# Decoder layer with mLSTM, sliding-window attention and a routed expert MLP

A Trainium2 kernel in raw Bass, and a series of changes to it. Each change is traced through the code, then its result is given.

The kernel gives each engine its own program and orders the programs only by semaphore counts. The first part streams projection weights through a ring of slots and computes the mLSTM and attention parts into `mix`. A loop over five row tiles then normalizes each group, transposes it, projects it, applies a layer norm to `X` and computes router logits, passing each tile between gpsimd, scalar, tensor and vector engines. The expert part runs 32 blocks plus up to 16 overflow blocks: each gathers up to 128 token rows into `xg`, multiplies them by 12 streamed weight chunks, scales the product into `ysb` and scatters it to `y_dram`. At the end the sync engine loads the four expert rows of each token, and the gpsimd and vector engines sum them with the residual for the last layer norm.

## The inputs

The reference program's inputs, by name, type and shape:

~~~text
x_prompt: float32 [1, 512, 1024]
x_sample: float32 [8, 1, 1024]
cache_swa_k: float32 [1, 8, 128, 2, 64]
cache_swa_v: float32 [1, 8, 128, 2, 64]
state_mlstm_C: float32 [1, 8, 4, 128, 128]
state_mlstm_n: float32 [1, 8, 4, 128]
state_mlstm_m: float32 [1, 8, 4]
meta_tokens: float32 [16, 1024]
rel_bias: float32 [32, 8]
w_in: float32 [1, 1024, 2824]
b_igate: float32 [1, 4]
b_fgate: float32 [1, 4]
attn_sinks: float32 [1, 8]
g_mlstm_out: float32 [1, 512]
g_attn_out: float32 [1, 512]
w_out: float32 [1, 1024, 1024]
ln1_g: float32 [1, 1024]
ln1_b: float32 [1, 1024]
w_router: float32 [1, 1024, 32]
b_router: float32 [1, 32]
w_moe1: float32 [1, 32, 1024, 2048]
b_moe1: float32 [1, 32, 2048]
w_moe2: float32 [1, 32, 1024, 1024]
b_moe2: float32 [1, 32, 1024]
ln2_g: float32 [1, 1024]
ln2_b: float32 [1, 1024]
~~~

## The kernel

This version passes the check below. Parts that the changes do not touch are left out, as marked.

~~~python
from contextlib import ExitStack
import numpy as np
import concourse.bass as bass
from concourse import mybir
ALU = mybir.AluOpType
ACT = mybir.ActivationFunctionType
F32 = mybir.dt.float32
I32 = mybir.dt.int32
U32 = mybir.dt.uint32
AX = mybir.AxisListType.X
P = 128
D = 1024
KT = D // P
SEQ, NS, NM = 512, 8, 16
NT = SEQ // P
META = 32
SM = META + NM
COLS = SEQ + SM
H, DV = 4, 128
HA, G, HD = 8, 4, 64
NB, B8 = 8, 8
E, TOPK = 32, 4
BLK = P
OVER = 16
NTOK = SEQ + NS
ALPHA = 2.0 ** 0.25
EPS = 1e-5
LIMIT, SWI = 7.0, 1.702
NEG = -1e30
BIG = 4096.0
CH = 256
RELW = 384
RING = 12
STREAM = 6
SLOT = [3, 4, 5, 0, 1, 2, 6, 7, 8, 9, 10, 11]
CHUNKS = [("o", 1536), ("o", 1792), ("kv", 2568), ("v", 1024), ("v", 1280), ("k", 512), ("k", 768),
          ("q", 0), ("q", 256), ("a", 2056), ("a", 2056)]
def small(tt):
    return tt == NT
def rows_of(tt):
    return SM if small(tt) else P
def cols_of(tt):
    return slice(P * tt, P * tt + rows_of(tt))
# ... lines 44 to 63 left out
PLAN = projection_plan()
BANKS_A = 6
def stream_incs(s):
    return 64 if s < len(CHUNKS) and CHUNKS[s][0] == "a" else 16
def streamed(s):
    return sum(stream_incs(t) for t in range(s % STREAM, s + 1, STREAM))
N_STREAM = len(CHUNKS) + 4
BEFORE = [sum(stream_incs(t) for t in range(s, N_STREAM, STREAM)) if s < STREAM else 0 for s in range(RING)]
def chunk_units(c):
    kind = CHUNKS[c][0]
    last = (kind, c, NT) if kind in ("o", "kv", "v") else (kind, 2 * c + 1, 1)
    return unit_index(*last) + 1
def emptied(n, engine):
    return sum(u[3] == engine for u in PLAN[:n])
def unit_index(*key):
    return [u[:3] for u in PLAN].index(key)
class Chain:
    def __init__(self, eng, sem):
        self.eng, self.sem, self.count, self.base, self.start, self.per_round = eng, sem, {}, {}, {}, {}
    def __call__(self, ins, sem=None, wait=True):
        s = self.sem if sem is None else sem
        self.count[s.name] = self.count.get(s.name, 0) + 1
        ins.then_inc(s, 1)
        if wait:
            self.eng.wait_ge(s, self.base.get(s.name, 0) + self.count[s.name])
    def loop(self, per_round):
        self.start = {s.name: self.count.get(s.name, 0) for s, _ in per_round}
        self.per_round = {s.name: n for s, n in per_round}
    def start_round(self, rnd):
        self.count = dict(self.start)
        self.base = {k: rnd * n for k, n in self.per_round.items()}
    def end_round(self):
        assert self.count == {k: self.start[k] + n for k, n in self.per_round.items()}, (self.count, self.start)
def decoder_layer(nc, x_prompt, x_sample, cache_k, cache_v, st_C, st_n, st_m, meta, rel_bias, w_in, b_ig, b_fg,
# ... lines 98 to 100 left out
    x1_dram = nc.dram_tensor("x1_rows", (NTOK, D), F32).ap()
    y_dram = nc.dram_tensor("expert_rows", (NTOK * TOPK, D), F32).ap()
    band_dram = nc.dram_tensor("relative_bias_band", (HA, P, 2 * P), F32).ap()
# ... lines 104 to 107 left out
    with ctx:
        def sb(name, n, dt=F32):
            return ctx.enter_context(nc.sbuf_tensor(name, [P, n], dt))
        def sem(name):
            return ctx.enter_context(nc.semaphore(name))
        ring = ctx.enter_context(nc.sbuf_tensor("ring", [P, RING, 2048], F32))
        X = ctx.enter_context(nc.sbuf_tensor("X", [P, NT + 1, D], F32))
        mix = ctx.enter_context(nc.sbuf_tensor("mix", [P, NT + 1, D], F32))
        xT_t = sb("xT", KT * COLS)
        qmT = ctx.enter_context(nc.sbuf_tensor("qmT", [P, H, COLS], F32))
        kmT = ctx.enter_context(nc.sbuf_tensor("kmT", [P, H, COLS], F32))
        kn = ctx.enter_context(nc.sbuf_tensor("kn", [P, NT + 1, 512], F32))
        vaug = ctx.enter_context(nc.sbuf_tensor("vaug", [P, NT + 1, H * (DV + 1)], F32))
        kva = ctx.enter_context(nc.sbuf_tensor("kva", [P, NT + 1, CH], F32))
        kaT = sb("kaT", COLS)
        cst = ctx.enter_context(nc.sbuf_tensor("cst", [P, 4, P], F32))
        ident, strict, causal, ones = (cst[:, i, :] for i in range(4))
        GC = ctx.enter_context(nc.sbuf_tensor("GC", [P, NT + 1, 68], F32))
        sm_t = sb("smalls", 1120)
        small_at = [0]
        def sml(n, rows=P):
            a = small_at[0]
            small_at[0] += n
            assert small_at[0] <= 1120
            return sm_t[0:rows, a:a + n]
        def chunk(s):
            return ring[:, s, :].rearrange("p (k n) -> p k n", k=KT)
        def rowpair(s):
            return ring[:, s, :].rearrange("p (k n) -> p k n", k=2)
# ... lines 137 to 144 left out
        ST = ring[0:68, 10, 1024:1024 + COLS]
# ... lines 146 to 148 left out
        WV, CT, NUM = (ring[:, 11, 516 * i:516 * (i + 1)].rearrange("p (h c) -> p h c", h=H) for i in range(3))
# ... lines 150 to 178 left out
        RK = vf[:, 1728:1888].rearrange("p (t e) -> p t e", e=E)
        SEL = vf[:, 1888:2048].rearrange("p (t e) -> p t e", e=E)
        LG = vf[:, 2048:2208].rearrange("p (t e) -> p t e", e=E)
        GT_ = vf[:, 2208:2368].rearrange("p (t e) -> p t e", e=E)
        OH = xT_t[:, 0:640].rearrange("p (t k e) -> p t k e", k=TOPK, e=E)
        OG = xT_t[:, 640:1280].rearrange("p (t k e) -> p t k e", k=TOPK, e=E)
# ... lines 185 to 189 left out
        GTT = ring[0:E, 5, 0:NTOK]
# ... lines 191 to 215 left out
        NUMS = sml(32).rearrange("p (b h) -> p b h", h=H)
# ... lines 217 to 244 left out
        tabi = ctx.enter_context(nc.sbuf_tensor("tabi", [1, 4 * 49 + 4], I32))
        tab = tabi[:, 0:196].rearrange("p (j c) -> p j c", c=4)
        PS = ctx.enter_context(nc.psum_tensor("PS", [P, 8, 512], F32))
        def bank(i):
            return PS[:, i, :]
        def heads(b0):
            return PS[:, b0:b0 + 2, :].rearrange("p b (h c) -> p (b h) c", c=256)[:, :, 0:DV + 1]
        cst_in, rel_in, relw_out, band_in, wg_in, gb_in = (sem(n) for n in ("cst_in", "rel_in", "relw_out", "band_in", "wg_in", "gb_in"))
# ... lines 253 to 264 left out
        rms_pow, rms_scaled, mt_mm, mt_cp, op_mm, ln_stat = (sem(n) for n in ("rms_pow", "rms_scaled", "mt_mm", "mt_cp", "op_mm", "ln_stat"))
        ln_pow, ln_nb, ln_norm, x1_done, x1_mm, x1_cp = (sem(n) for n in ("ln_pow", "ln_nb", "ln_norm", "x1_done", "x1_mm", "x1_cp"))
        lg_mm, lg_done, b1_mm, b1_cp, iota_done, top_done = (sem(n) for n in ("lg_mm", "lg_done", "b1_mm", "b1_cp", "iota_done", "top_done"))
        gexp_done, sel_ready, rank_mm, tab_ready, p_ready, idx_mm = (sem(n) for n in ("gexp_done", "sel_ready", "rank_mm", "tab_ready", "p_ready", "idx_mm"))
        idx_ready, xg_in, xt_mm, xt_ready, chunk_used, h_read = (sem(n) for n in ("idx_ready", "xg_in", "xt_mm", "xt_ready", "chunk_used", "h_read"))
        g_ready, sig_ready, a_ready, y_read, y_out, cur_ready = (sem(n) for n in ("g_ready", "sig_ready", "a_ready", "y_read", "y_out", "cur_ready"))
        psum_clean, gt_mm, gt_cp, b2_mm, y_half, f_stat = (sem(n) for n in ("psum_clean", "gt_mm", "gt_cp", "b2_mm", "y_half", "f_stat"))
        f_pow, f_nb, f_norm, f_done, yt_used, f_chain = (sem(n) for n in ("f_pow", "f_nb", "f_norm", "f_done", "yt_used", "f_chain"))
        sync_steps, pool_steps = sem("sync_steps"), sem("pool_steps")
        x_in = [sem(f"x_in{i}") for i in range(NT + 1)]
        slot_in = [sem(f"slot_in{i}") for i in range(RING)]
        yt_in = [sem("yt_in0"), sem("yt_in1")]
        fin_out = [sem("fin_out0"), sem("fin_out1")]
        block = ctx.enter_context(nc.Block())
        def moe_landed(c, j):
            return j * 16 + (BEFORE[SLOT[c]] + 16)
        @block.sync
        def _(sp):
# ... lines 283 to 287 left out
            for s, (kind, col) in enumerate(CHUNKS):
                if s >= STREAM:
                    sp.wait_ge(unit_mm, chunk_units(s - STREAM))
                if kind != "a":
                    sp.dma_start(chunk(s % STREAM), w_in_v[:, :, col:col + CH]).then_inc(slot_in[s % STREAM], 16)
                else:
                    first = 2 * (s - len(CHUNKS) + 2)
# ... lines 295 to 303 left out
            def load_chunk(e, c):
                s = SLOT[c]
                if c < 8:
                    sp.dma_start(chunk(s), w1[0, bass.ds(e, 1), :, CH * c:CH * c + CH].rearrange(
                        "e (k p) n -> p (e k) n", p=P)).then_inc(slot_in[s], 16)
                else:
                    d = c - 8
                    sp.dma_start(rowpair(s), w2[0, bass.ds(e, 1), 2 * P * d:2 * P * d + 2 * P, :].rearrange(
                        "e (k p) n -> p (e k) n", p=P)).then_inc(slot_in[s], 16)
# ... lines 313 to 331 left out
                with sp.If(q < n_over):
                    e = sp.value_load(tab[0:1, bass.ds(q + E, 1), 0], min_val=0, max_val=E - 1)
                    for c in range(12):
                        sp.wait_ge(chunk_used, q * 12 + (E * 12 + c - 11))
                        load_chunk(e, c)
            blocks = n_over + E
            sp.wait_ge(y_out, blocks * 16 + 16)
            sp.sem_inc(sync_steps, 1)
            sp.wait_ge(chunk_used, blocks * 12)
            sp.sem_inc(sync_steps, 1)
            sp.wait_ge(xg_in, blocks * 16 + 16)
            sp.wait_ge(shift_out, 32)
            yv = y_dram.rearrange("(t k) n -> t k n", k=TOPK)
            sp.dma_start(b2sb, b2.rearrange("o e n -> (o e) n")).then_inc(b2_in, 16)
            def load_rows(tt):
                r = NS if small(tt) else P
                sp.dma_start(Yt[tt % 2][0:r], yv[P * tt:P * tt + r]).then_inc(yt_in[tt % 2], 16)
# ... lines 349 to 360 left out
            sp.wait_ge(fin_out[1], 32)
        @block.gpsimd
        def _(pool):
            link = Chain(pool, pool_chain)
            dma = pool.dma_start
            dma(cst[:, 0:4, :], consts.rearrange("p (i n) -> p i n", i=4)).then_inc(cst_in, 16)
            dma(nxt[0:1, 3:4], consts[0:1, 0:1]).then_inc(y_out, 16)
            dma(rel_c, rel_consts).then_inc(rel_in, 16)
            dma(relt, rel_bias).then_inc(rel_in, 16)
            with nc.allow_non_contiguous_dma(reason="a few small columns"):
                dma(wgs, w_in_v[:, :, 2048:2056]).then_inc(wg_in, 16)
                dma(big_b[0:4, :], b_ig.rearrange("o h -> h o")).then_inc(gb_in, 16)
                dma(bf_b[32:36, :], b_fg.rearrange("o h -> h o")).then_inc(gb_in, 16)
                dma(gcol[:, 0:4], g_m.rearrange("o (c p) -> p (o c)", p=P)).then_inc(gb_in, 16)
                dma(gcol[:, 4:8], g_a.rearrange("o (c p) -> p (o c)", p=P)).then_inc(gb_in, 16)
                dma(sinkb, bass.AP(sinks.tensor, 0, [[0, P], [1, HA]])).then_inc(gb_in, 16)
                for kv in range(2):
                    for b in range(NS):
                        r0 = 32 * kv + G * b
                        dma(sks[r0:r0 + G, 0:1], bass.AP(sinks.tensor, G * kv, [[1, G], [1, 1]])).then_inc(gb_in, 16)
            dma(sm_st, st_m.rearrange("o b h -> (o b) h")).then_inc(sm_in, 16)
            dma(nsb, st_n.rearrange("o b h d -> (o b) (h d)")).then_inc(sn_in, 16)
# ... lines 383 to 387 left out
            dma(vs_out[0, :, 0:P - 1].rearrange("b k h d -> b k (h d)"),
                cache_v[0, :, 1:P].rearrange("b k h d -> b k (h d)")).then_inc(shift_out, 16)
            pool.wait_ge(rel_done, 1)
            dma(band_dram, bass.AP(relx.tensor, relx.offset + P - 1, [list(relx.ap[0]), [-1, P], [1, 2 * P]])).then_inc(relw_out, 16)
            pool.wait_ge(unit_dve, emptied(unit_index("kv", 2, NT) + 1, "dve"))
            for b in range(NS):
                dma(cK[P - 1:P, b, :], kva[b:b + 1, NT, 0:P]).then_inc(cnew_in, 16)
# ... lines 395 to 398 left out
            dma(vp_out[0, 0].rearrange("k h d -> k (h d)"), kva[:, NT - 1, P:2 * P]).then_inc(state_out, 16)
            pool.wait_ge(gate_rows, 1)
            dma(mp_out.rearrange("o b h -> h (o b)"), ST[64:68, SEQ - 1:SEQ]).then_inc(state_out, 16)
            pool.wait_ge(unit_mm, chunk_units(len(CHUNKS) - 1))
            pool.wait_ge(relw_out, 16)
            dma(band, band_dram.rearrange("h r c -> r h c")).then_inc(band_in, 16)
            for kv in range(2):
# ... lines 406 to 408 left out
            dma(wr, w_router.rearrange("o (k p) n -> p (o k) n", p=P)).then_inc(router_in, 16)
            dma(br, bass.AP(b_router.tensor, 0, [[0, P], [1, E]])).then_inc(router_in, 16)
            pool.wait_ge(s_gates, 1)
            dma(ms_out.rearrange("o b h -> (o b) h"), smt).then_inc(state_out, 16)
            pool.wait_ge(fin_copied, 1)
            dma(Cp_out.rearrange("o b h v d -> v (o b h) d"), WV.rearrange("p h c -> p (h c)")[:, 0:512].rearrange(
                "p (h d) -> p h d", h=H)).then_inc(prompt_C_out, 16)
            dma(np_out.rearrange("o b h d -> (o b h) d"), nfin).then_inc(prompt_C_out, 16)
            pool.wait_ge(s_hdone, 1)
            dma(ns_out.rearrange("o b h d -> (o b) (h d)"), nsb).then_inc(ns_done, 16)
            dma(Cs_out.rearrange("o b h v d -> v (o b h) d"), Cst).then_inc(state_out, 16)
            dma(lng, bass.AP(ln1_g.tensor, 0, [[0, P], [1, D]])).then_inc(ln_in, 16)
            dma(lnb, bass.AP(ln1_b.tensor, 0, [[0, P], [1, D]])).then_inc(ln_in, 16)
            dma(b1rows, b1.rearrange("o e n -> (o e) n")).then_inc(b1_in, 16)
            nc.gpsimd.memset(powc, -0.5).then_inc(pool_chain, 1)
            link.count[pool_chain.name] = 1
            nc.gpsimd.iota(iota, [[1, 768]], base=0, channel_multiplier=0, allow_small_or_imprecise_dtypes=True)
            nc.gpsimd.iota(tokid, [[P, NT + 1]], base=0, channel_multiplier=1,
                           allow_small_or_imprecise_dtypes=True).then_inc(iota_done, 1)
            for tt in range(NT + 1):
                r = NS if small(tt) else P
                pool.wait_ge(sq_done, tt + 1)
                link(nc.gpsimd.tensor_scalar(rs2[0:r], ss2[0:r], 1.0 / 512, EPS, ALU.mult, ALU.add))
                nc.gpsimd.tensor_tensor(rs2[0:r], rs2[0:r], powc[0:r, 0:2], ALU.pow).then_inc(rms_pow, 1)
                pool.wait_ge(ln_stat, tt + 1)
                link(nc.gpsimd.tensor_scalar(rstd[0:r], bag[0:r, 1:2], 1.0, EPS, ALU.mult, ALU.add))
                nc.gpsimd.tensor_tensor(rstd[0:r], rstd[0:r], powc[0:r, 0:1], ALU.pow).then_inc(ln_pow, 1)
                pool.wait_ge(x1_done, tt + 1)
                dma(x1_dram[P * tt:P * tt + r, :], X[0:r, tt, :]).then_inc(x1_out, 16)
            dma(lng, bass.AP(ln2_g.tensor, 0, [[0, P], [1, D]])).then_inc(ln2_in, 16)
            dma(lnb, bass.AP(ln2_b.tensor, 0, [[0, P], [1, D]])).then_inc(ln2_in, 16)
            def gather(j):
                pool.wait_ge(idx_ready, j + 1)
                if not isinstance(j, int) or j > 0:
                    pool.wait_ge(xt_mm, j)
                pool.sem_inc(pool_steps, 1)
                nc.gpsimd.indirect_dma_start(out=xg, out_offset=None, in_=x1_dram, in_offset=bass.IndirectOffsetOnAxis(
                    ap=nxi[:, 0:1].bitcast(U32), axis=0)).then_inc(xg_in, 16)
            def scatter(j):
                pool.wait_ge(y_read, j + 2)
                pool.sem_inc(pool_steps, 1)
                nc.gpsimd.indirect_dma_start(out=y_dram, out_offset=bass.IndirectOffsetOnAxis(
                    ap=cui[:, 1:2].bitcast(U32), axis=0), in_=ysb, in_offset=None,
                    bounds_check=NTOK * TOPK - 1, oob_is_err=False).then_inc(y_out, 16)
            pool.wait_ge(x1_out, 16 * (NT + 1))
            gather(0)
            with pool.Fori(0, E) as j:
# ... lines 456 to 462 left out
            for tt in range(NT + 1):
                r = NS if small(tt) else P
                Y = Yt[tt % 2]
                pool.wait_ge(yt_in[tt % 2], 16 * (tt // 2 + 1))
                nc.gpsimd.tensor_tensor(Y[0:r, 2, :], Y[0:r, 2, :], Y[0:r, 3, :], ALU.add).then_inc(y_half, 1)
                pool.wait_ge(f_stat, tt + 1)
                link(nc.gpsimd.tensor_scalar(rstd[0:r], bag[0:r, 1:2], 1.0, EPS, ALU.mult, ALU.add))
                nc.gpsimd.tensor_tensor(rstd[0:r], rstd[0:r], powc[0:r, 0:1], ALU.pow).then_inc(f_pow, 1)
        @block.scalar
        def _(act):
# ... lines 473 to 528 left out
            for n in range(NT):
# ... lines 530 to 534 left out
                for half in range(2):
                    act.wait_ge(at_tr, 2 * n + half + 1)
                    kk = 8 * half
                    v = PS[:, 4 + 2 * half:6 + 2 * half, :].rearrange("p b (k q) -> p (b k) q", q=P)
                    if n == 0:
                        nc.scalar.copy(PTa[0:SM, kk:kk + 8:2, :], v[0:SM, 0::2, :])
                        nc.scalar.copy(PTa[:, kk + 1:kk + 8:2, :], v[:, 1::2, :]).then_inc(at_pt, 1)
                    else:
                        nc.scalar.copy(PTa[:, kk:kk + 8, :], v).then_inc(at_pt, 1)
            act.wait_ge(at_out, NT)
            act.wait_ge(s_att, 1)
            for tt in range(NT + 1):
                r = NS if small(tt) else P
                for g in range(2):
                    ins = nc.scalar.activation(xsq[0:r, :], mix[0:r, tt, 512 * g:512 * g + 512], ACT.Square,
                                               accum_out=ss2[0:r, g:g + 1])
                    link(ins) if g == 0 else ins.then_inc(sq_done, 1)
                act.wait_ge(rms_pow, tt + 1)
                nc.scalar.mul(mix[0:r, tt, 0:512], mix[0:r, tt, 0:512], rs2[0:r, 0:1])
                nc.scalar.mul(mix[0:r, tt, 512:1024], mix[0:r, tt, 512:1024], rs2[0:r, 1:2]).then_inc(rms_scaled, 1)
                act.wait_ge(ln_nb, tt + 1)
                nc.scalar.activation(X[0:r, tt, :], X[0:r, tt, :], ACT.Identity, bias=nbias[0:r, :],
                                     scale=rstd[0:r, :]).then_inc(ln_norm, 1)
            act.wait_ge(top_done, 1)
            for tt in range(NT + 1):
                r = NS if small(tt) else P
                ins = nc.scalar.activation(gat[0:r, tt, :], top8[0:r, tt, 0:TOPK], ACT.Exp, bias=ntop[0:r, tt:tt + 1],
                                           accum_out=gsum[0:r, tt:tt + 1])
            ins.then_inc(gexp_done, 1)
            act.wait_ge(tab_ready, 1)
            act.sem_inc(y_read, 1)
            def expert_block(j):
                for i in range(4):
                    act.wait_ge(g_ready, j * 4 + (i + 1))
                    nc.scalar.activation(sg, gt, ACT.Sigmoid, scale=SWI).then_inc(sig_ready, 1)
                act.wait_ge(chunk_used, j * 12 + 12)
                act.wait_ge(cur_ready, j + 1)
                act.wait_ge(y_out, j * 16 + 16)
                for half in range(2):
                    ins = nc.scalar.mul(ysb[:, 512 * half:512 * half + 512], bank(4 + half), cur[:, 2:3])
                ins.then_inc(y_read, 1)
            with act.Fori(0, E) as j:
                expert_block(j)
            n_over = act.value_load(tabi[0:1, 196:197], min_val=0, max_val=OVER)
# ... lines 579 to 587 left out
        def _(pe):
            mm, tr = nc.tensor.matmul, nc.tensor.transpose
            def emptied_unit(*key):
                u = unit_index(*key)
                who = PLAN[u][3]
                pe.wait_ge(unit_act if who == "act" else unit_dve, emptied(u + 1, who))
            pe.wait_ge(cst_in, 16)
            pe.wait_ge(rel_in, 32)
            mm(bank(7)[0:HA, 0:RELW], relt, rel_c[:, 0:RELW], start=True, stop=True).then_inc(rel_mm, 1)
            for u, (kind, a, b, who) in enumerate(PLAN):
                dst = bank(u % BANKS_A)
# ... lines 599 to 601 left out
                if kind == "x":
                    if b == 0:
                        pe.wait_ge(x_in[a], 32 if small(a) else 16)
                    r = rows_of(a)
                    for k in range(4):
# ... lines 607 to 667 left out
            def new_state(n, k_rows, wv):
                pe.wait_ge(wv_ready, n)
                for h in range(H):
                    ins = mm(heads(4)[:, h, :], k_rows[:, DV * h:DV * h + DV], wv[:, h, :], start=True, stop=True)
                ins.then_inc(state_mm, 1)
# ... lines 673 to 686 left out
            for h in range(H):
                tr(bank(0)[:, DV * h:DV * h + DV], CT[:, h, 0:DV], ident)
            tr(bank(1)[0:H, 0:P], CT[:, :, DV], ident).then_inc(fin_mm, 1)
            pe.wait_ge(s_sel, 1)
            mm(bank(6)[:, 0:NS * H], ones[0:NS, :], Asel.rearrange("p b h -> p (b h)"), start=True, stop=True).then_inc(s_amm, 1)
            pe.wait_ge(fin_copied, 1)
            for b in range(NS):
# ... lines 694 to 696 left out
                for h in range(H):
                    mm(bank(b % 2)[:, DV * h:DV * h + DV], vm[:, DV * h:DV * h + DV], kn[0:NS, NT, DV * h:DV * h + DV],
                       start=True, stop=True)
                mm(bank(2 + b % 2), ident[0:NS, b:b + 1].to_broadcast([NS, P]), qs, start=True, stop=True).then_inc(s_outer, 1)
            pe.wait_ge(s_num, NS)
            for h in range(H):
# ... lines 703 to 716 left out
            pe.wait_ge(ss_cp, 1)
            tr(bank(4)[0:64, 0:P], STs, ident).then_inc(st_mm, 1)
            pe.wait_ge(s_pn, 1)
            tr(bank(5)[:, 0:64], SEx, ident[0:64, 0:64]).then_inc(sp_mm, 1)
            pe.wait_ge(sp_cp, 1)
            pe.wait_ge(cv_in, 16)
# ... lines 723 to 763 left out
                    prev = kva[0:k0, NT if n == 0 else n - 1, v]
                    dst = bank(0)[:, HD * h:HD * h + HD]
                    mm(dst, PTa[0:k0, 2 * h, :], prev, start=True, stop=False)
                    ins = mm(dst, PTa[:, 2 * h + 1, :], kva[:, n, v], start=False, stop=True)
                ins.then_inc(at_pv, 1)
            pe.wait_ge(at_out, NT)
            for tt in range(NT + 1):
                r = NS if small(tt) else P
                pe.wait_ge(rms_scaled, tt + 1)
                if tt:
                    pe.wait_ge(mt_cp, tt)
                for k in range(KT):
                    ins = tr(bank(k // 4)[:, P * (k % 4):P * (k % 4) + r], mix[0:r, tt, P * k:P * k + P], ident[0:r, 0:r])
                ins.then_inc(mt_mm, 1)
                pe.wait_ge(mt_cp, tt + 1)
                if tt:
                    pe.wait_ge(ln_stat, tt)
                for half in range(2):
                    for k in range(KT):
                        s = len(CHUNKS) + k // 2
                        if tt == 0 and half == 0 and k % 2 == 0:
                            pe.wait_ge(slot_in[s % STREAM], streamed(s))
                        ins = mm(bank(2 + half)[0:r, :], mixT[tt % 2][:, k, 0:r],
                                 rowpair(s % STREAM)[:, k % 2, 512 * half:512 * half + 512],
                                 start=(k == 0), stop=(k == KT - 1))
                ins.then_inc(op_mm, 1)
                pe.wait_ge(x1_done, tt + 1)
                if tt:
                    pe.wait_ge(x1_cp, tt)
                for k in range(KT):
                    ins = tr(bank(4 + k // 4)[:, P * (k % 4):P * (k % 4) + r], X[0:r, tt, P * k:P * k + P], ident[0:r, 0:r])
                ins.then_inc(x1_mm, 1)
                pe.wait_ge(x1_cp, tt + 1)
                if tt == 0:
                    pe.wait_ge(router_in, 32)
                else:
                    pe.wait_ge(lg_done, tt)
# ... lines 801 to 816 left out
            def list_block(j):
                pe.wait_ge(p_ready, j + 1)
                for t in range(NT + 1):
                    ins = mm(bank(6)[:, 0:3], PS1[:, t, :], v3[:, t, :], start=(t == 0), stop=(t == NT))
                ins.then_inc(idx_mm, 1)
            def turn_block(j):
                pe.wait_ge(xg_in, j * 16 + 16)
                for k in range(KT):
                    ins = tr(bank(2 + k // 4)[:, P * (k % 4):P * (k % 4) + P], xg[:, P * k:P * k + P], ident)
                ins.then_inc(xt_mm, 1)
            def first_product(j):
                for i in range(4):
                    pe.wait_ge(h_read, j * 4 + (i + 1))
                    for c in (2 * i, 2 * i + 1):
                        pe.wait_ge(slot_in[SLOT[c]], moe_landed(c, j))
                        for par in range(2):
                            o = P * (2 * (c % 2) + par)
                            for k in range(KT):
                                ins = mm(bank(i % 2)[:, o:o + P], chunk(SLOT[c])[:, k, par:par + 255:2],
                                         xgT[:, k, :], start=(k == 0), stop=(k == KT - 1))
                        ins.then_inc(chunk_used, 1)
                    if i == 0:
                        pe.wait_ge(idx_ready, j + 1)
                        list_block(j + 1)
            def expert_block(j):
                pe.wait_ge(xt_ready, j + 1)
                first_product(j)
                pe.wait_ge(y_read, j + 1)
                for d in range(4):
                    pe.wait_ge(slot_in[SLOT[8 + d]], moe_landed(8 + d, j))
                    pe.wait_ge(a_ready, j * 4 + (d + 1))
                    for f in (2 * d, 2 * d + 1):
                        for half in range(2):
                            ins = mm(bank(4 + half), aT[:, f, :], rowpair(SLOT[8 + d])[:, f % 2, 512 * half:512 * half + 512],
                                     start=(f == 0), stop=(f == KT - 1))
                    ins.then_inc(chunk_used, 1)
                    if d == 1:
                        turn_block(j + 1)
            list_block(0)
            turn_block(0)
            with pe.Fori(0, E) as j:
                expert_block(j)
            n_over = pe.value_load(tabi[0:1, 196:197], min_val=0, max_val=OVER)
            with pe.Fori(0, OVER) as q:
                with pe.If(q < n_over):
                    expert_block(q + E)
            pe.wait_ge(idx_ready, n_over + (E + 1))
            for tt in range(NT + 1):
                ins = tr(bank(6 + tt // 4)[0:E, P * (tt % 4):P * (tt % 4) + P], GT_[:, tt, :], ident)
            ins.then_inc(gt_mm, 1)
            pe.wait_ge(gt_cp, 1)
            pe.wait_ge(b2_in, 16)
            pe.wait_ge(y_read, n_over + (E + 1))
            for tt in range(NT + 1):
                r = NS if small(tt) else P
                if tt >= 2:
                    pe.wait_ge(f_stat, tt - 1)
                for half in range(2):
                    ins = mm(bank(2 * (tt % 2) + half)[0:r, :], GTT[:, P * tt:P * tt + r], b2sb[:, 512 * half:512 * half + 512],
                             start=True, stop=True)
                ins.then_inc(b2_mm, 1)
        @block.vector
        def _(dve):
            V = nc.vector
# ... lines 881 to 894 left out
            for u, (kind, a, b, who) in enumerate(PLAN):
# ... lines 896 to 945 left out
                if (kind, a, b) == ("v", 4, NT):
# ... lines 947 to 957 left out
                    for cs in (pmeta, pprompt):
                        link(V.tensor_tensor(ST[64:68, cs], rc[:, cs], ra[:, cs], ALU.add))
                        link(V.tensor_copy(ST[0:4, cs], rb[:, cs]))
                        ins = V.tensor_copy(ST[32:36, cs], ra[:, cs])
                        link(ins) if cs is pmeta else ins.then_inc(gate_rows, 1)
                if (kind, a) == ("mb", H - 1):
                    link(V.tensor_tensor(wg[:, 0:NT, :], GC[:, 0:NT, 0:4], Me[:, 1:NT + 1, :], ALU.subtract))
                    link(V.tensor_tensor(wg[META:SM, NT, :], GC[META:SM, NT, 0:4], Me[META:SM, 0, :], ALU.subtract))
                    link(V.tensor_tensor(dec, Me[:, 0:NT, :], Me[:, 1:NT + 1, :], ALU.subtract))
                    link(V.tensor_tensor(wint, Me[:, 0:NT, :], GC[:, 0:NT, 32:36], ALU.subtract))
                    V.tensor_scalar(emt, GC[:, 0:NT, 64:68], -1.0, None, ALU.mult).then_inc(col_gates, 1)
            def cols4(ap, r0=0, r1=P, n=DV + 1):
                return ap.unsqueeze(2).to_broadcast([r1 - r0, H, n])
# ... lines 971 to 1004 left out
            def h8(ap):
                return ap.rearrange("p (h c) -> p h c", h=H)
# ... lines 1007 to 1072 left out
                dve.wait_ge(at_pv, n + 1)
                link(V.tensor_tensor(mix[:, n, 512:1024].rearrange("p (h c) -> p h c", h=HA),
                                     bank(0).rearrange("p (h c) -> p h c", h=HA),
                                     den4.unsqueeze(2).to_broadcast([P, HA, HD]), ALU.mult), at_out)
            dve.wait_ge(ln_in, 32)
            dve.wait_ge(router_in, 32)
            for tt in range(NT + 1):
                r = NS if small(tt) else P
                dve.wait_ge(mt_mm, tt + 1)
                mT = mixT[tt % 2]
                link(V.tensor_tensor(mT[:, :, 0:r], PS[:, 0:2, :].rearrange("p b (k n) -> p (b k) n", n=P)[:, :, 0:r],
                                     gcol.unsqueeze(2).to_broadcast([P, KT, r]), ALU.mult), mt_cp)
                dve.wait_ge(op_mm, tt + 1)
                z = X[0:r, tt, :]
                link(V.scalar_tensor_tensor(z, z, ALPHA, PS[0:r, 2:4, :].rearrange("p b n -> p (b n)"), ALU.mult, ALU.add))
                for half in range(2):
                    link(V.bn_stats(bst[0:r, 6 * half:6 * half + 6], z[:, 512 * half:512 * half + 512]))
                link(V.bn_aggr(bag[0:r, 0:2], bst[0:r, :]), ln_stat)
                dve.wait_ge(ln_pow, tt + 1)
                link(V.scalar_tensor_tensor(nbias[0:r], bag[0:r, 0:1], -1.0, rstd[0:r], ALU.mult, ALU.mult), ln_nb)
                dve.wait_ge(ln_norm, tt + 1)
                link(V.tensor_tensor(z, z, lng[0:r, :], ALU.mult))
                link(V.tensor_tensor(z, z, lnb[0:r, :], ALU.add), x1_done)
                dve.wait_ge(x1_mm, tt + 1)
                link(V.tensor_copy(mT[:, :, 0:r], PS[:, 4:6, :].rearrange("p b (k n) -> p (b k) n", n=P)[:, :, 0:r]), x1_cp)
                dve.wait_ge(lg_mm, tt + 1)
                link(V.tensor_tensor(LG[0:r, tt, :], bank(6)[0:r, 0:E], br[0:r, :], ALU.add), lg_done)
            dve.wait_ge(b1_mm, 1)
            link(V.tensor_copy(b1T.rearrange("p c e -> p (c e)"), bank(0)), b1_cp)
            dve.wait_ge(iota_done, 1)
            link(V.memset(idxf, 99.0))
# ... lines 1104 to 1159 left out
            def list_block(j, e, off):
                link(V.tensor_tensor(PS1, iota[:, bass.ds(off, P)].unsqueeze(1).to_broadcast([P, NT + 1, P]),
                                     RK[:, :, bass.ds(e, 1)].to_broadcast([P, NT + 1, P]), ALU.is_equal))
                link(V.tensor_copy(v3[:, :, 1:3], T2[:, :, bass.ds(e, 1), :].rearrange("p t o c -> p t (o c)")), p_ready)
            def read_list(j):
                dve.wait_ge(idx_mm, j + 1)
                link(V.tensor_copy(nxi[:, 0:1], bank(6)[:, 0:1]))
                link(V.tensor_scalar(nxi[:, 1:2], bank(6)[:, 1:2], BIG, None, ALU.add))
                link(V.tensor_copy(nxt[:, 2:3], bank(6)[:, 2:3]), idx_ready)
            def read_turned(j):
                dve.wait_ge(xt_mm, j + 1)
                link(V.tensor_copy(xgT, PS[:, 2:4, :].rearrange("p b (k n) -> p (b k) n", n=P)), xt_ready, wait=False)
            list_block(0, 0, 0)
            read_list(0)
            read_turned(0)
            def expert_block(j, e):
                link.start_round(j)
                dve.wait_ge(xt_ready, j + 1)
                link(V.tensor_copy(b1c, b1T[:, :, bass.ds(e, 1)].rearrange("p c o -> p (c o)")))
                en = dve.value_load(tab[0:1, bass.ds(j + 1, 1), 0], min_val=0, max_val=E - 1)
                off = dve.value_load(tab[0:1, bass.ds(j + 1, 1), 1], min_val=0, max_val=5 * P)
                list_block(j + 1, en, off)
                for i in range(4):
                    dve.wait_ge(chunk_used, j * 12 + (2 * i + 2))
                    link(V.tensor_tensor(ht, bank(i % 2).rearrange("p (c n) -> p c n", c=4),
                                         b1c[:, 4 * i:4 * i + 4].unsqueeze(2).to_broadcast([P, 4, P]), ALU.add), h_read)
                    link(V.tensor_scalar(gt, ht[:, 0::2, :], LIMIT, None, ALU.min), g_ready)
                    link(V.tensor_scalar(lt, ht[:, 1::2, :], LIMIT, -LIMIT, ALU.min, ALU.max))
                    link(V.scalar_tensor_tensor(lt, lt, 1.0, gt, ALU.add, ALU.mult))
                    dve.wait_ge(sig_ready, j * 4 + (i + 1))
                    link(V.tensor_tensor(aT[:, 2 * i:2 * i + 2, :], lt, sg, ALU.mult), a_ready)
                    if i == 1:
                        dve.wait_ge(y_read, j + 1)
                        dve.wait_ge(y_out, j * 16 + 16)
                        link(V.tensor_copy(cur[:, 0:3], nxt[:, 0:3]), cur_ready)
                        dve.wait_ge(xg_in, j * 16 + 16)
                        read_list(j + 1)
                read_turned(j + 1)
                link.end_round()
            link.loop([(dve_chain, 12), (p_ready, 1), (idx_ready, 1), (xt_ready, 1), (h_read, 4), (g_ready, 4), (a_ready, 4),
                       (cur_ready, 1)])
# ... lines 1201 to 1207 left out
            link = Chain(dve, f_chain)
            dve.wait_ge(gt_mm, 1)
            link(V.tensor_copy(GTT[:, 0:SEQ], bank(6)[0:E, :]))
            link(V.tensor_copy(GTT[:, SEQ:NTOK], bank(7)[0:E, 0:NS]), gt_cp)
            dve.wait_ge(ln2_in, 32)
            for tt in range(NT + 1):
                r = NS if small(tt) else P
                Y, z = Yt[tt % 2], zb[tt % 2][0:r, :]
                if tt >= 2:
                    dve.wait_ge(fin_out[tt % 2], 16 * (tt // 2))
                dve.wait_ge(b2_mm, tt + 1)
                b0 = 2 * (tt % 2)
                link(V.scalar_tensor_tensor(z, X[0:r, tt, :], ALPHA, PS[0:r, b0:b0 + 2, :].rearrange("p b n -> p (b n)"),
# ... lines 1221 to 1223 left out
                link(V.tensor_tensor(z, z, Y[0:r, 1, :], ALU.add))
                dve.wait_ge(y_half, tt + 1)
                link(V.tensor_tensor(z, z, Y[0:r, 2, :], ALU.add), yt_used)
                for half in range(2):
# ... lines 1228 to 1249 left out
_INS = ["x_prompt", "x_sample", "cache_swa_k", "cache_swa_v", "state_mlstm_C", "state_mlstm_n", "state_mlstm_m",
        "meta_tokens", "rel_bias", "w_in", "b_igate", "b_fgate", "attn_sinks", "g_mlstm_out", "g_attn_out", "w_out",
        "ln1_g", "ln1_b", "w_router", "b_router", "w_moe1", "b_moe1", "w_moe2", "b_moe2", "ln2_g", "ln2_b"]
_OUTS = [(1, SEQ, D), (NS, 1, D), (1, 1, P, 2, HD), (1, 1, P, 2, HD), (1, 1, H, DV, DV), (1, 1, H, DV), (1, 1, H),
         (1, NS, P, 2, HD), (1, NS, P, 2, HD), (1, NS, H, DV, DV), (1, NS, H, DV), (1, NS, H)]
def kernel(**inputs):
# ... lines 1256 to 1262 left out
    for name, a in named:
        arrays[f"in_{name}_dram"] = a
        args.append(nc.dram_tensor(f"in_{name}_dram", a.shape, _mybir.dt.from_np(a.dtype), kind="ExternalInput").ap())
    for i, shape in enumerate(_OUTS):
        args.append(nc.dram_tensor(f"out_{i}_dram", shape, F32, kind="ExternalOutput").ap())
# ... lines 1268 to 1271 left out
~~~

## The check

Each version is built for the chip and then run in the instruction-level simulator with its race detector on. The run must end, and the outputs must be finite and agree with the reference within bounds. A version can fail by a data race (a PSUM bank conflict among them), a semaphore race, a deadlock, NaN or inf, wrong values, a read of memory that it has not written, or a refusal by the build. The simulator fills memory that was never written with NaN and refuses most reads of bytes that still belong to an earlier tile.

## Change 1, to the kernel above

This one passes the check and is taken as given; some later changes start from it.

~~~diff
--- before.py
+++ after.py
@@ -335,7 +335,7 @@
                         sp.wait_ge(chunk_used, q * 12 + (E * 12 + c - 11))
                         load_chunk(e, c)
             blocks = n_over + E
-            sp.wait_ge(y_out, blocks * 16 + 16)
+            sp.wait_ge(y_out, blocks * 16)
             sp.sem_inc(sync_steps, 1)
             sp.wait_ge(chunk_used, blocks * 12)
             sp.sem_inc(sync_steps, 1)
@@ -364,7 +364,6 @@
             link = Chain(pool, pool_chain)
             dma = pool.dma_start
             dma(cst[:, 0:4, :], consts.rearrange("p (i n) -> p i n", i=4)).then_inc(cst_in, 16)
-            dma(nxt[0:1, 3:4], consts[0:1, 0:1]).then_inc(y_out, 16)
             dma(rel_c, rel_consts).then_inc(rel_in, 16)
             dma(relt, rel_bias).then_inc(rel_in, 16)
             with nc.allow_non_contiguous_dma(reason="a few small columns"):
@@ -445,7 +444,7 @@
                 nc.gpsimd.indirect_dma_start(out=xg, out_offset=None, in_=x1_dram, in_offset=bass.IndirectOffsetOnAxis(
                     ap=nxi[:, 0:1].bitcast(U32), axis=0)).then_inc(xg_in, 16)
             def scatter(j):
-                pool.wait_ge(y_read, j + 2)
+                pool.wait_ge(y_read, j + 1)
                 pool.sem_inc(pool_steps, 1)
                 nc.gpsimd.indirect_dma_start(out=y_dram, out_offset=bass.IndirectOffsetOnAxis(
                     ap=cui[:, 1:2].bitcast(U32), axis=0), in_=ysb, in_offset=None,
@@ -562,14 +561,13 @@
                                            accum_out=gsum[0:r, tt:tt + 1])
             ins.then_inc(gexp_done, 1)
             act.wait_ge(tab_ready, 1)
-            act.sem_inc(y_read, 1)
             def expert_block(j):
                 for i in range(4):
                     act.wait_ge(g_ready, j * 4 + (i + 1))
                     nc.scalar.activation(sg, gt, ACT.Sigmoid, scale=SWI).then_inc(sig_ready, 1)
                 act.wait_ge(chunk_used, j * 12 + 12)
                 act.wait_ge(cur_ready, j + 1)
-                act.wait_ge(y_out, j * 16 + 16)
+                act.wait_ge(y_out, j * 16)
                 for half in range(2):
                     ins = nc.scalar.mul(ysb[:, 512 * half:512 * half + 512], bank(4 + half), cur[:, 2:3])
                 ins.then_inc(y_read, 1)
@@ -824,7 +822,7 @@
                 for k in range(KT):
                     ins = tr(bank(2 + k // 4)[:, P * (k % 4):P * (k % 4) + P], xg[:, P * k:P * k + P], ident)
                 ins.then_inc(xt_mm, 1)
-            def first_product(j):
+            def first_product(j, width):
                 for i in range(4):
                     pe.wait_ge(h_read, j * 4 + (i + 1))
                     for c in (2 * i, 2 * i + 1):
@@ -832,16 +830,25 @@
                         for par in range(2):
                             o = P * (2 * (c % 2) + par)
                             for k in range(KT):
-                                ins = mm(bank(i % 2)[:, o:o + P], chunk(SLOT[c])[:, k, par:par + 255:2],
-                                         xgT[:, k, :], start=(k == 0), stop=(k == KT - 1))
+                                ins = mm(bank(i % 2)[:, o:o + width], chunk(SLOT[c])[:, k, par:par + 255:2],
+                                         xgT[:, k, 0:width], start=(k == 0), stop=(k == KT - 1))
                         ins.then_inc(chunk_used, 1)
                     if i == 0:
                         pe.wait_ge(idx_ready, j + 1)
                         list_block(j + 1)
-            def expert_block(j):
+            def expert_block(j, widths, rows=None):
                 pe.wait_ge(xt_ready, j + 1)
-                first_product(j)
-                pe.wait_ge(y_read, j + 1)
+                if rows is None:
+                    first_product(j, widths[0])
+                else:
+                    with pe.If(rows > widths[1]):
+                        first_product(j, widths[0])
+                    with pe.Else():
+                        with pe.If(rows > widths[2]):
+                            first_product(j, widths[1])
+                        with pe.Else():
+                            first_product(j, widths[2])
+                pe.wait_ge(y_read, j)
                 for d in range(4):
                     pe.wait_ge(slot_in[SLOT[8 + d]], moe_landed(8 + d, j))
                     pe.wait_ge(a_ready, j * 4 + (d + 1))
@@ -855,18 +862,19 @@
             list_block(0)
             turn_block(0)
             with pe.Fori(0, E) as j:
-                expert_block(j)
+                rows = pe.value_load(tab[0:1, bass.ds(j, 1), 2], min_val=0, max_val=NTOK)
+                expert_block(j, (P, 96, 64), rows)
             n_over = pe.value_load(tabi[0:1, 196:197], min_val=0, max_val=OVER)
             with pe.Fori(0, OVER) as q:
                 with pe.If(q < n_over):
-                    expert_block(q + E)
+                    expert_block(q + E, (P,))
             pe.wait_ge(idx_ready, n_over + (E + 1))
             for tt in range(NT + 1):
                 ins = tr(bank(6 + tt // 4)[0:E, P * (tt % 4):P * (tt % 4) + P], GT_[:, tt, :], ident)
             ins.then_inc(gt_mm, 1)
             pe.wait_ge(gt_cp, 1)
             pe.wait_ge(b2_in, 16)
-            pe.wait_ge(y_read, n_over + (E + 1))
+            pe.wait_ge(y_read, n_over + E)
             for tt in range(NT + 1):
                 r = NS if small(tt) else P
                 if tt >= 2:
@@ -1189,8 +1197,8 @@
                     dve.wait_ge(sig_ready, j * 4 + (i + 1))
                     link(V.tensor_tensor(aT[:, 2 * i:2 * i + 2, :], lt, sg, ALU.mult), a_ready)
                     if i == 1:
-                        dve.wait_ge(y_read, j + 1)
-                        dve.wait_ge(y_out, j * 16 + 16)
+                        dve.wait_ge(y_read, j)
+                        dve.wait_ge(y_out, j * 16)
                         link(V.tensor_copy(cur[:, 0:3], nxt[:, 0:3]), cur_ready)
                         dve.wait_ge(xg_in, j * 16 + 16)
                         read_list(j + 1)
~~~

## Change 2, on top of change 1

~~~diff
--- before.py
+++ after.py
@@ -364,6 +364,7 @@
             link = Chain(pool, pool_chain)
             dma = pool.dma_start
             dma(cst[:, 0:4, :], consts.rearrange("p (i n) -> p i n", i=4)).then_inc(cst_in, 16)
+            dma(nxt[0:1, 3:4], consts[0:1, 0:1]).then_inc(y_out, 16)
             dma(rel_c, rel_consts).then_inc(rel_in, 16)
             dma(relt, rel_bias).then_inc(rel_in, 16)
             with nc.allow_non_contiguous_dma(reason="a few small columns"):
~~~

This change adds, at the start of the gpsimd program, a DMA of one element into `nxt[0:1, 3:4]` that raises `y_out` by 16. Two things are to be checked: whether `act.wait_ge(y_out, j * 16)` holds the writes of `ysb` until the previous scatter has landed, and whether `sp.wait_ge(y_out, blocks * 16)` holds the reads of `y_dram` until the last scatter has landed.

The added DMA puts 16 on `y_out` and `scatter(j)` adds 16 more, so scatter j - 1 is known to have landed only at j * 16 + 16. The scalar engine waits for `j * 16`: in block 1 that is 16, which the DMA alone supplies, so this wait does not hold the writes of `ysb` for scatter 0. At the end `blocks * 16` is met by the DMA and `blocks - 1` scatters, which leaves the last one uncounted before `y_dram` is read.

The vector engine meets the same deficit sooner. In block 1, at `i == 1`, `dve.wait_ge(y_read, j)` asks for 1, the count that also lets scatter 0 be issued. `dve.wait_ge(y_out, j * 16)` asks for 16, already there. Then `V.tensor_copy(cur[:, 0:3], nxt[:, 0:3])` overwrites `cur` with nothing to show that scatter 0 has read its indices from `cui[:, 1:2]`, the integer view of `cur`.

The scalar engine's rewrite of `ysb` needs `cur_ready` of 2, raised by this very copy, so the copy comes first.

Verdict: it fails with a data race.

Result: the version failed with a data race.

~~~text
RaceCondition: Single-core race (core 0)
WRITE(smalls) without proper synchronization with prior op READ(smalls) that updates y_out to 32, but this WRITE only waited on y_out >= 16.
Prior Instruction I-554 :  PL DMACopy out=[dt.float32@expert_rows_set:[[1024, 2080], [1, 1024]]] in=[dt.float32@mix_set+3072:[[5120, 128], [1, 1024]], dt.uint32@smalls_set+956:[[1120, 128], [1, 1]], R[Pool_val_2079_552]] queue=qPoolDynamic mode=Copy oob_is_err=False cce_op=AluOpType.bypass single_packet=False ant_dge_precooked=False  update:S[y_out]+=16
Current Instruction I-4014 : DVE TensorCopy wait:S[y_out]>=R[DVE_tmp_4011] out=[dt.float32@smalls_set+955:[[1120, 128], [1, 3]]] in=[dt.float32@smalls_set+951:[[1120, 128], [1, 3]]]  update:S[cur_ready]++1
~~~

## Change 3, on top of change 1

~~~diff
--- before.py
+++ after.py
@@ -1199,7 +1199,7 @@
                     if i == 1:
                         dve.wait_ge(y_read, j)
                         dve.wait_ge(y_out, j * 16)
-                        link(V.tensor_copy(cur[:, 0:3], nxt[:, 0:3]), cur_ready)
+                        link(V.tensor_copy(cur, nxt), cur_ready)
                         dve.wait_ge(xg_in, j * 16 + 16)
                         read_list(j + 1)
                 read_turned(j + 1)
~~~

This change makes the vector engine copy the whole of `nxt` into `cur`, where columns 0 to 2 were copied before. Two things are to be checked: whether `cur` and `nxt` agree in shape and the waits on `y_read` and `y_out` cover all of `cur`, and whether every element of `nxt` has been written before the copy reads it.

In block j the copy follows `dve.wait_ge(y_read, j)` and `dve.wait_ge(y_out, j * 16)`. The first count comes after the scalar engine's multiplies by `cur[:, 2:3]` in block j - 1, the second after the scatter that reads `cui[:, 1:2]`. Both readers are finished before any column of `cur` is overwritten. The kernel's `nxt[0:1, 3:4]` shows that the whole of `nxt` includes a column 3.

`read_list` fills `nxt` through `nxi[:, 0:1]`, `nxi[:, 1:2]` and `nxt[:, 2:3]`, which are columns 0, 1 and 2. Column 3 had its store from `dma(nxt[0:1, 3:4], consts[0:1, 0:1])`, one element in partition 0 of 128, and the version it starts from has dropped that line.

In block 0, at `i == 1`, both waits ask for 0 and pass, and `V.tensor_copy(cur, nxt)` reads column 3 unwritten. On a chip the stale bytes would land in column 3 of `cur`, which neither reader uses, so only the simulator's rule on unwritten memory is broken.

Verdict: it reads memory that it has not written, or goes out of bounds.

Result: the version read memory that it had not written, or went out of bounds.

~~~text
RuntimeError: Attempt to read data for sbuf tensor smalls (id: 18) accessed memory that's partially uninitialized
~~~

## Change 4, to the kernel above

This one passes the check and is taken as given; later changes start from it.

~~~diff
--- before.py
+++ after.py
@@ -268,7 +268,7 @@
         gexp_done, sel_ready, rank_mm, tab_ready, p_ready, idx_mm = (sem(n) for n in ("gexp_done", "sel_ready", "rank_mm", "tab_ready", "p_ready", "idx_mm"))
         idx_ready, xg_in, xt_mm, xt_ready, chunk_used, h_read = (sem(n) for n in ("idx_ready", "xg_in", "xt_mm", "xt_ready", "chunk_used", "h_read"))
         g_ready, sig_ready, a_ready, y_read, y_out, cur_ready = (sem(n) for n in ("g_ready", "sig_ready", "a_ready", "y_read", "y_out", "cur_ready"))
-        psum_clean, gt_mm, gt_cp, b2_mm, y_half, f_stat = (sem(n) for n in ("psum_clean", "gt_mm", "gt_cp", "b2_mm", "y_half", "f_stat"))
+        gt_mm, gt_cp, b2_mm, y_half, f_stat = (sem(n) for n in ("gt_mm", "gt_cp", "b2_mm", "y_half", "f_stat"))
         f_pow, f_nb, f_norm, f_done, yt_used, f_chain = (sem(n) for n in ("f_pow", "f_nb", "f_norm", "f_done", "yt_used", "f_chain"))
         sync_steps, pool_steps = sem("sync_steps"), sem("pool_steps")
         x_in = [sem(f"x_in{i}") for i in range(NT + 1)]
~~~

## Change 5, on top of change 4

~~~diff
--- before.py
+++ after.py
@@ -425,11 +425,16 @@
             nc.gpsimd.iota(iota, [[1, 768]], base=0, channel_multiplier=0, allow_small_or_imprecise_dtypes=True)
             nc.gpsimd.iota(tokid, [[P, NT + 1]], base=0, channel_multiplier=1,
                            allow_small_or_imprecise_dtypes=True).then_inc(iota_done, 1)
-            for tt in range(NT + 1):
+            def rms_power(tt):
                 r = NS if small(tt) else P
                 pool.wait_ge(sq_done, tt + 1)
                 link(nc.gpsimd.tensor_scalar(rs2[0:r], ss2[0:r], 1.0 / 512, EPS, ALU.mult, ALU.add))
                 nc.gpsimd.tensor_tensor(rs2[0:r], rs2[0:r], powc[0:r, 0:2], ALU.pow).then_inc(rms_pow, 1)
+            rms_power(0)
+            for tt in range(NT + 1):
+                r = NS if small(tt) else P
+                if tt < NT:
+                    rms_power(tt + 1)
                 pool.wait_ge(ln_stat, tt + 1)
                 link(nc.gpsimd.tensor_scalar(rstd[0:r], bag[0:r, 1:2], 1.0, EPS, ALU.mult, ALU.add))
                 nc.gpsimd.tensor_tensor(rstd[0:r], rstd[0:r], powc[0:r, 0:1], ALU.pow).then_inc(ln_pow, 1)
@@ -543,7 +548,7 @@
                         nc.scalar.copy(PTa[:, kk:kk + 8, :], v).then_inc(at_pt, 1)
             act.wait_ge(at_out, NT)
             act.wait_ge(s_att, 1)
-            for tt in range(NT + 1):
+            def group_norms(tt):
                 r = NS if small(tt) else P
                 for g in range(2):
                     ins = nc.scalar.activation(xsq[0:r, :], mix[0:r, tt, 512 * g:512 * g + 512], ACT.Square,
@@ -552,6 +557,11 @@
                 act.wait_ge(rms_pow, tt + 1)
                 nc.scalar.mul(mix[0:r, tt, 0:512], mix[0:r, tt, 0:512], rs2[0:r, 0:1])
                 nc.scalar.mul(mix[0:r, tt, 512:1024], mix[0:r, tt, 512:1024], rs2[0:r, 1:2]).then_inc(rms_scaled, 1)
+            group_norms(0)
+            for tt in range(NT + 1):
+                r = NS if small(tt) else P
+                if tt < NT:
+                    group_norms(tt + 1)
                 act.wait_ge(ln_nb, tt + 1)
                 nc.scalar.activation(X[0:r, tt, :], X[0:r, tt, :], ACT.Identity, bias=nbias[0:r, :],
                                      scale=rstd[0:r, :]).then_inc(ln_norm, 1)
@@ -767,17 +777,17 @@
                     ins = mm(dst, PTa[:, 2 * h + 1, :], kva[:, n, v], start=False, stop=True)
                 ins.then_inc(at_pv, 1)
             pe.wait_ge(at_out, NT)
-            for tt in range(NT + 1):
+            def project(tt):
                 r = NS if small(tt) else P
                 pe.wait_ge(rms_scaled, tt + 1)
-                if tt:
-                    pe.wait_ge(mt_cp, tt)
+                if tt >= 2:
+                    pe.wait_ge(x1_cp, tt - 1)
                 for k in range(KT):
                     ins = tr(bank(k // 4)[:, P * (k % 4):P * (k % 4) + r], mix[0:r, tt, P * k:P * k + P], ident[0:r, 0:r])
                 ins.then_inc(mt_mm, 1)
                 pe.wait_ge(mt_cp, tt + 1)
-                if tt:
-                    pe.wait_ge(ln_stat, tt)
+                if tt >= 2:
+                    pe.wait_ge(ln_stat, tt - 1)
                 for half in range(2):
                     for k in range(KT):
                         s = len(CHUNKS) + k // 2
@@ -787,11 +797,14 @@
                                  rowpair(s % STREAM)[:, k % 2, 512 * half:512 * half + 512],
                                  start=(k == 0), stop=(k == KT - 1))
                 ins.then_inc(op_mm, 1)
+            project(0)
+            for tt in range(NT + 1):
+                r = NS if small(tt) else P
+                if tt < NT:
+                    project(tt + 1)
                 pe.wait_ge(x1_done, tt + 1)
-                if tt:
-                    pe.wait_ge(x1_cp, tt)
                 for k in range(KT):
-                    ins = tr(bank(4 + k // 4)[:, P * (k % 4):P * (k % 4) + r], X[0:r, tt, P * k:P * k + P], ident[0:r, 0:r])
+                    ins = tr(bank(k // 4)[:, P * (k % 4):P * (k % 4) + r], X[0:r, tt, P * k:P * k + P], ident[0:r, 0:r])
                 ins.then_inc(x1_mm, 1)
                 pe.wait_ge(x1_cp, tt + 1)
                 if tt == 0:
@@ -1076,15 +1089,21 @@
                                      den4.unsqueeze(2).to_broadcast([P, HA, HD]), ALU.mult), at_out)
             dve.wait_ge(ln_in, 32)
             dve.wait_ge(router_in, 32)
+            def turned_rows(tt):
+                r = NS if small(tt) else P
+                dve.wait_ge(mt_mm, tt + 1)
+                link(V.tensor_tensor(mixT[tt % 2][:, :, 0:r], PS[:, 0:2, :].rearrange("p b (k n) -> p (b k) n", n=P)[:, :, 0:r],
+                                     gcol.unsqueeze(2).to_broadcast([P, KT, r]), ALU.mult), mt_cp)
+            turned_rows(0)
             for tt in range(NT + 1):
                 r = NS if small(tt) else P
-                dve.wait_ge(mt_mm, tt + 1)
+                if tt < NT:
+                    turned_rows(tt + 1)
                 mT = mixT[tt % 2]
-                link(V.tensor_tensor(mT[:, :, 0:r], PS[:, 0:2, :].rearrange("p b (k n) -> p (b k) n", n=P)[:, :, 0:r],
-                                     gcol.unsqueeze(2).to_broadcast([P, KT, r]), ALU.mult), mt_cp)
                 dve.wait_ge(op_mm, tt + 1)
                 z = X[0:r, tt, :]
-                link(V.scalar_tensor_tensor(z, z, ALPHA, PS[0:r, 2:4, :].rearrange("p b n -> p (b n)"), ALU.mult, ALU.add))
+                b0 = 2 + 2 * (tt % 2)
+                link(V.scalar_tensor_tensor(z, z, ALPHA, PS[0:r, b0:b0 + 2, :].rearrange("p b n -> p (b n)"), ALU.mult, ALU.add))
                 for half in range(2):
                     link(V.bn_stats(bst[0:r, 6 * half:6 * half + 6], z[:, 512 * half:512 * half + 512]))
                 link(V.bn_aggr(bag[0:r, 0:2], bst[0:r, :]), ln_stat)
@@ -1094,7 +1113,7 @@
                 link(V.tensor_tensor(z, z, lng[0:r, :], ALU.mult))
                 link(V.tensor_tensor(z, z, lnb[0:r, :], ALU.add), x1_done)
                 dve.wait_ge(x1_mm, tt + 1)
-                link(V.tensor_copy(mT[:, :, 0:r], PS[:, 4:6, :].rearrange("p b (k n) -> p (b k) n", n=P)[:, :, 0:r]), x1_cp)
+                link(V.tensor_copy(mT[:, :, 0:r], PS[:, 0:2, :].rearrange("p b (k n) -> p (b k) n", n=P)[:, :, 0:r]), x1_cp)
                 dve.wait_ge(lg_mm, tt + 1)
                 link(V.tensor_tensor(LG[0:r, tt, :], bank(6)[0:r, 0:E], br[0:r, :], ALU.add), lg_done)
             dve.wait_ge(b1_mm, 1)
~~~

This change starts each tile's group norm, transposes and output projection before the previous tile's layer norm, and moves the transposes of `X` to banks 0 and 1. Two things are to be checked: whether banks 0 and 1 and `rs2` are each rewritten only after their last reader, and whether `project` accumulates into the banks that the `scalar_tensor_tensor` with `b0` reads.

Banks 0 and 1 take the transposes of `project(0)`, of `project(1)`, then of `X` for tile 0, and so on. Before each next write the tensor engine has waited for the vector engine's read of the last, by `mt_cp` inside `project` and by `x1_cp` after the transposes of `X`. `rs2` is rewritten for tile tt + 1 once `sq_done` reaches tt + 2. The Square that raises it sits behind tile tt's two multiplies in the scalar queue, strict FIFO by the Trainium skill's page "PSUM — Partial Sum Buffer". Both hold.

`project` accumulates into `bank(2 + half)`, banks 2 and 3 for every tile, while the vector engine reads from `b0 = 2 + 2 * (tt % 2)`. For tile 0 it runs `turned_rows(1)`, raising `mt_cp` to 2, then waits for `op_mm` of 1 and reads banks 2 and 3. That same `mt_cp` releases `project(1)`, whose `ln_stat` wait needs `tt >= 2`, so its matmuls write bank 2 during that read, unordered.

Tile 1 would also read banks 4 and 5, where `project` puts nothing, but tile 0's read comes first.

Verdict: it fails with a data race.

Result: the version failed with a data race.

~~~text
PsumBankConflict: PSUM bank conflict (core 0): DVE READ(PS) and the earlier PE WRITE(PS) both use PSUM bank 2, partitions 0-31, and nothing orders them: the earlier instruction is PE instruction #860 and engine DVE is only synchronized with PE instructions through #859. Two engines may not access one 2048-byte PSUM bank within the same 32-partition quadrant at the same time, reads included and whether or not their bytes overlap (here partitions 0-127 on PE and 0-127 on DVE): the bank is one single-ported RAM per partition and the hardware does not arbitrate. On trn2 the NEFF runs to completion and NRT reports TRAINIUM_NC_ERROR_TYPE_PSUM_COLLISION (NRT_EXEC_COMPLETED_WITH_ERR, code 1004), a colliding read can return corrupted data and a colliding Activation or DVE write is mostly dropped; measured for every pairing of a PE write, an Activation read or write and a DVE read or write in one block, clean across quadrants and across banks. Order the two with a semaphore wait, or put them on different banks. (neuron-cc's scheduler fences such pairs, in a pass concourse does not run; Tile serializes the accesses to each PSUM bank.)
[cut]
~~~
